# A change to a kernel

A Trainium2 kernel in raw Bass. Each change is traced through the code before it is run; then its result is given, and at the end why.

## The inputs

From the reference program:

~~~python
D_MODEL = 1024
BATCH = 1
SEQ = 512
DEPTH = 1
N_MIXERS = 2
N_HYENA_LAYERS = (DEPTH + N_MIXERS - 1) // N_MIXERS
N_NA_LAYERS = DEPTH // N_MIXERS
GRID_W = 64
RMS_EPS = 1e-6
HY_SHORT_CONV = 3
HY_EMB_DIM = 33
HY_N_BANDS = (HY_EMB_DIM - 1) // 2
HY_FILTER_WIDTH = 64
HY_FAST_DECAY_PCT = 0.3
HY_SLOW_DECAY_PCT = 1.5
HY_DECAY_TARGET = 1e-2
NA_HEADS = 16
NA_HEAD_DIM = D_MODEL // NA_HEADS
NA_KH = 8
NA_KW = 16
FFN_HIDDEN = -(-8 * D_MODEL // (3 * 256)) * 256
DEPTH_2 = 2
CHUNK = 64
N_MEM = 256
A_GROUPS = 4
A_GROUP_DIM = 128
A_WIDTH = A_GROUPS * A_GROUP_DIM
A_BLOCK = 128
FOX_HEADS = 8
FOX_HEAD_DIM = 64
FOX_WIDTH = FOX_HEADS * FOX_HEAD_DIM
Q_BLOCK = 128
POOL_WINDOWS = (2, 4, 8, 16)
POOL_GROUP_DIM = 128
POOL_WIDTH = len(POOL_WINDOWS) * POOL_GROUP_DIM
CONV_WIDTH = 512
CONV_K = 3
MIX_WIDTH = 1024
EVEN_IN = 2 * A_WIDTH + 3 * FOX_WIDTH + FOX_HEADS
ODD_IN = POOL_WIDTH + 3 * CONV_WIDTH
XA_HEADS = 4
XA_HEAD_DIM = 128
XA_WIDTH = XA_HEADS * XA_HEAD_DIM
def setup_inputs(seed=0):
    out = dict(first_inputs(seed))
    for name, value in second_inputs(seed + 1).items():
        if name != "x":
            out[name + "_2"] = value
    return out
def setup_inputs(seed=0):
    import zlib
    import numpy as np
    out = dict(_drawn_inputs(seed))
    spreads = {}
    factors = {'norm_ffn': 2.74,
     'hy_f_b1': 8.0,
     'hy_f_b2': 8.0,
     'hy_f_b3': 8.0,
     'hy_f_freq': 8.0,
     'g_xa_2': 8.0,
     'g_mem_2': 5.503,
     'xa_gq_2': 8.0,
     'xa_gk_2': 8.0,
     'e_g_qn_2': 6.017,
     'e_g_kn_2': 5.236,
     'o_s_pool_2': 2.932}
    for name, (base, spread) in spreads.items():
        noise = np.random.default_rng([zlib.crc32(name.encode()), seed]).standard_normal(out[name].shape)
        drawn = base * np.exp(spread * noise) if base else spread * noise
        out[name] = __import__('jax').numpy.asarray(drawn.astype(out[name].dtype))
    for name, factor in factors.items():
        out[name] = (out[name] * factor).astype(out[name].dtype)
    return out
~~~

## The kernel

This version passes the check below. Parts that the changes do not touch are left out, as marked.

~~~python
import math
from contextlib import ExitStack, contextmanager
import numpy as np
import concourse.bass as bass
from concourse import mybir
P = 128
T = 512
D = 1024
KT = D // P
TT = T // P
FF = -(-(8 * D) // (3 * 256)) * 256
FT = FF // P
M = 256
BLK = 2048
HALF_BLK = BLK // 2
BLK_HALVES = (slice(0, HALF_BLK), slice(HALF_BLK, BLK))
EPS = 1e-6
NEG = -1e30
HEADS, HD = 8, 64
XH, XD = 4, 128
CH = 64
MIXED_AT = 58 * 1024
# ... lines 23 to 31 left out
def param_columns():
    col, at = {}, 0
    for name, n in PARAM_A + PARAM_B:
        col[name] = at
        at += n
    for name in PARAM_64:
        col[name] = at
# ... lines 39 to 70 stand in the diff
    feat = np.concatenate([t[None, :], np.cos(arg), -np.sin(arg)]).astype(f32)[:, even_odd]
    n = even_odd.astype(f64)
    ang = math.pi * ((n[:, None] * (2.0 * np.arange(256) + 1.0)[None, :]) % (2 * NF)) / NF
    fwd = np.stack([np.cos(ang), -np.sin(ang)], 1).reshape(TT, P, 512).transpose(1, 0, 2).reshape(P, BLK)
    inv = np.stack([np.cos(ang.T), -np.sin(ang.T)]) * (2.0 / NF)
# ... lines 76 to 92 stand in the diff
        for j in range(2):
            if h + 1 < XH:
                order.append(("S", h + 1, j))
# ... lines 96 to 100 left out
class Count:
    def __init__(self, sem, step=1):
        self.sem, self.step, self.n, self.i, self.per = sem, step, 0, None, 0
    def value(self, back=0):
        v = self.step * (self.n - back)
        return v if self.i is None else self.i * (self.step * self.per) + v
    def next(self, k=1):
        self.n += k
        return self.value()
@contextmanager
def counted_loop(eng, trips, counts):
# ... lines 112 to 116 left out
    for c, per in counts.items():
        assert c.n - start[c] == per, (c.sem, c.n - start[c], per)
        c.i, c.n = None, c.n + per * (trips - 1)
def build(nc, ins, out):
# ... lines 121 to 123 left out
    AX = mybir.AxisListType
# ... lines 125 to 127 left out
    def at(name, shape, dtype=F32, offset=None):
        size = 4 * int(np.prod(shape[1:]))
        if offset is None:
            offset = base[0]
            base[0] = -(-(offset + size) // 32) * 32
        assert offset + size <= END, name
        return nc.alloc_sbuf_tensor_at(name, list(shape), dtype, offset=offset)
# ... lines 135 to 139 left out
    small = at("small", [P, 136])
# ... lines 141 to 146 left out
    a_at = base[0]
    a_hi = at("a_hi", [P, KT, T], F32R)
    a_lo = at("a_lo", [P, KT, T], F32R)
    tmp_at = base[0]
    tmp = [at(f"tmp{i}", [P, T]) for i in range(5)]
    rstd = at("rstd", [P, T])
    sumsq_at = base[0]
# ... lines 154 to 161 stand in the diff
    def par(name, k=0, rows=P):
        return param[0:rows, COL[name] + k:COL[name] + k + 1]
    ident = c("ident", P)
    def area(start=None):
        pos = [region if start is None else start]
        def put(name, shape, dtype=F32):
            t = at(name, shape, dtype, offset=pos[0])
            pos[0] += -(-4 * int(np.prod(shape[1:])) // 32) * 32
            return t
        return put, pos
    put, _ = area()
# ... lines 173 to 175 left out
    put, pos = area()
# ... lines 177 to 194 left out
    late_h, _ = area(h3_at)
# ... lines 196 to 203 left out
    net, _ = area(net_at)
# ... lines 205 to 213 left out
    for half, start in enumerate((a_at, eo_at)):
        y_lo_at = start + 8 * 4 * HALF
        y_hi.append(at(f"y_hi{half}", [P, 8, HALF], F32R, offset=start))
        y_lo.append(at(f"y_lo{half}", [P, 8, HALF], F32R, offset=y_lo_at))
        y_raw.append(at(f"y_raw{half}", [P, 8, HALF], offset=y_lo_at))
    put, _ = area()
# ... lines 220 to 248 stand in the diff
    m_hi = put("m_hi", [P, KT, M], F32R)
    m_lo = put("m_lo", [P, KT, M], F32R)
    k_tok = put("k_tok", [P, 2, T])
# ... lines 252 to 263 left out
    late_x, _ = area(mem_at)
    xo_hi = late_x("xo_hi", [P, XH, T], F32R)
    xo_lo = late_x("xo_lo", [P, XH, T], F32R)
    put, _ = area()
# ... lines 268 to 272 left out
    put, _ = area(region + MIXED_AT)
    yo_hi = put("yo_hi", [P, KT, T], F32R)
    yo_lo = put("yo_lo", [P, KT, T], F32R)
    put, _ = area()
    o_tok = put("o_tok", [P, TT, D])
    acc = ctx.enter_context(nc.psum_tensor("acc", [P, 4, 512], F32))
    aux = ctx.enter_context(nc.psum_tensor("aux", [P, 4, 512], F32))
    def sem(name):
        return ctx.enter_context(nc.semaphore(name))
    raw_ready = [sem(f"raw_ready{s}") for s in range(2)]
    raw_clear = sem("raw_clear")
    w_hi_ready = sem("w_hi_ready")
    w_lo_ready = sem("w_lo_ready")
    w_passed = sem("w_passed")
    acc_ready = sem("acc_ready")
    acc_free = sem("acc_free")
    aux_ready = sem("aux_ready")
    aux_free = sem("aux_free")
    act_input = sem("act_input")
    act_result = sem("act_result")
    act_step = sem("act_step")
    sine_ready = sem("sine_ready")
    tap_abs = sem("tap_abs")
    tap_sum = sem("tap_sum")
    eo_hi_ready = sem("eo_hi_ready")
    eo_ready = sem("eo_ready")
    y_hi_ready = sem("y_hi_ready")
    y_lo_ready = sem("y_lo_ready")
    pool_step = sem("pool_step")
    sq_ready = sem("sq_ready")
    pe_input = sem("pe_input")
    dve_step = sem("dve_step")
    out_done = sem("out_done")
    in_x = [sem(f"in_x{j}") for j in range(4)]
    in_ident, in_const, in_filter = sem("in_ident"), sem("in_const"), sem("in_filter")
# ... lines 308 to 314 stand in the diff
    assert DOWN[-1][1] == FT
    n_blocks = [0]
    block_outs = []
    mark, acc_mark = {}, {}
    def small_inputs(eng):
        r = 8
        for name, n in PARAM_A[1:] + PARAM_B:
# ... lines 322 to 324 left out
            dst, r0 = (row_a, r) if r < P else (row_b, r - P)
            eng.dma_start(dst[r0:r0 + n, :], a.rearrange("(r c) -> r c", c=P)).then_inc(in_param, 16)
# ... lines 327 to 332 left out
        for dst, name in ((fw1, "hy_f_w1"), (fw2, "hy_f_w2"), (fw3, "hy_f_w3")):
            eng.dma_start(dst[:, :], ins[name][0]).then_inc(in_filter, 16)
        eng.dma_start(feat[:, :], ins["const_feat"]).then_inc(in_filter, 16)
        eng.dma_start(ca[:, P:NCA], ins["const_a"][:, P:NCA]).then_inc(in_const, 16)
# ... lines 337 to 345 left out
    def _(pe):
        lo_seen, acc_freed, aux_freed = Count(w_lo_ready), Count(acc_free), Count(aux_free)
        inputs, squares = Count(pe_input), Count(sq_ready)
        n_acc, n_aux, scores = [0], [0], [0]
        def block_done(outs):
            block_outs.append(outs + scores[0] if outs else 0)
            if outs:
                scores[0] = 0
        def open_acc(name=None):
            acc_mark[name] = n_acc[0]
            if n_acc[0] >= 4:
                pe.wait_ge(acc_free, acc_freed.next())
            n_acc[0] += 1
            return acc[:, (n_acc[0] - 1) % 4, :]
        def open_aux(name=None):
            if n_aux[0] >= 4:
                pe.wait_ge(aux_free, aux_freed.next())
            mark[name] = n_aux[0]
            n_aux[0] += 1
            return aux[:, (n_aux[0] - 1) % 4, :]
        def aux_result(name):
            pe.wait_ge(aux_free, mark[name] + 1)
        def operand(k=1):
            pe.wait_ge(pe_input, inputs.next(k))
        def second_half():
            pe.wait_ge(w_lo_ready, lo_seen.next())
        def block_in(k, width, whole=False):
            pe.wait_ge(w_lo_ready, lo_seen.next(2 if whole else 1))
            s = len(block_outs) % 2
            return [w[s][:, 0:k * width].rearrange("p (k c) -> p k c", k=k) for w in (w_hi, w_lo)]
        def exact(o, l_hi, l_lo, r_hi, r_lo, start, stop):
            nc.tensor.matmul(o, l_hi, r_hi, start=start, stop=False)
            nc.tensor.matmul(o, l_hi, r_lo, start=False, stop=False)
            return nc.tensor.matmul(o, l_lo, r_hi, start=False, stop=stop)
        def acc_result(name):
            pe.wait_ge(acc_free, acc_mark[name] + 1)
        def wide_block(r_hi, r_lo, kt=KT, outs=2, between=None, wait_from=KT, n=T, rows=P, name=None,
                       inside=None):
            wh, wl = block_in(kt, rows * outs, whole=kt * rows * outs <= HALF_BLK)
            for o in range(outs):
                bank = open_acc((name, o))
                for k in range(kt):
                    if k >= wait_from and o == 0:
                        operand()
                    if inside and o == 1 and k == kt // 2:
                        inside()
                    if o == 0 and k * rows * outs == HALF_BLK:
                        second_half()
                    cs = slice(o * rows, (o + 1) * rows)
                    last = exact(bank[0:rows, 0:n], wh[:, k, cs], wl[:, k, cs], r_hi[:, k, 0:n], r_lo[:, k, 0:n],
                                 k == 0, k == kt - 1)
                last.then_inc(acc_ready, 1)
                if between and o == 0:
                    between()
            block_done(outs)
        def token_blocks(l_hi, l_lo, tiles, name=None, between=None):
            banks = []
            for b in range(2):
                wh, wl = block_in(4, 512)
                for t in range(tiles):
# ... lines 406 to 413 left out
                    if b == 1:
                        last.then_inc(acc_ready, 1)
# ... lines 416 to 420 left out
        def stats(sums=sumsq, wait=True):
            if wait:
                pe.wait_ge(acc_free, n_acc[0] - 2)
            bank = open_aux("stats")
            nc.tensor.matmul(bank, ones[:, :], sums[:, :], start=True, stop=True).then_inc(aux_ready, 1)
        def stats_columns(*sums):
            bank = open_aux("stats_columns")
            for j, s in enumerate(sums):
# ... lines 429 to 435 stand in the diff
                n = part.shape[0]
                last = nc.tensor.transpose(bank[:, j * P:j * P + n], part, ident[0:n, 0:n])
            last.then_inc(aux_ready, 1)
        def plain(name, l, r, rows=P, n=T):
            bank = open_aux(name)
            nc.tensor.matmul(bank[0:rows, 0:n], l, r, start=True, stop=True).then_inc(aux_ready, 1)
        def out_projection(r_hi, r_lo, ready=0, after_first=None):
            for j in range(4):
                wide_block(r_hi, r_lo, wait_from=ready if j == 0 else KT)
# ... lines 445 to 547 left out
        def swiglu():
            wide_block(a_hi, a_lo, inside=stats, wait_from=0)
# ... lines 550 to 556 left out
            for pair in range(4):
                banks = []
                for k0, k1 in DOWN:
                    wh, wl = block_in(k1 - k0, 256)
                    for o in range(2):
                        if k0 == 0:
                            banks.append(open_acc())
                        cs = slice(o * P, (o + 1) * P)
# ... lines 565 to 572 left out
                        if k1 == FT:
                            last.then_inc(acc_ready, 1)
                    if k1 != FT:
                        last.then_inc(w_passed, 1)
                    block_done(2 if k1 == FT else 0)
        swiglu()
        def even_stats():
# ... lines 580 to 585 stand in the diff
                last = nc.tensor.matmul(bank[:, t * P:(t + 1) * P], g_tok[:, t, g * P:(g + 1) * P], w_sp[:, g, :],
                                        start=True, stop=True)
            last.then_inc(aux_ready, 1)
        wide_block(a_hi, a_lo, inside=even_stats, wait_from=0)
        wide_block(a_hi, a_lo)
# ... lines 591 to 637 stand in the diff
                for m in range(2):
                    acc_result((("key", layer), m))
                    transposes(("key", layer, m), [k_tok[:, m, h * P:(h + 1) * P] for h in range(XH)])
            def query_columns():
                bank = open_aux("query_columns")
                for h in range(XH):
                    pe.wait_ge(sq_ready, squares.next())
# ... lines 645 to 650 left out
                last.then_inc(aux_ready, 1)
            aux_result(("mem", layer, 3))
            token_blocks(m_hi, m_lo, 2, name=("key", layer))
            wide_block(a_hi, a_lo, wait_from=0, name=("query", layer, 0))
# ... lines 655 to 688 left out
        wide_block(a_hi, a_lo, inside=stats, wait_from=0)
# ... lines 690 to 708 left out
    def _(dve):
        V = nc.vector
        acc_done, acc_read = Count(acc_ready), Count(acc_free)
        aux_done, aux_read = Count(aux_ready), Count(aux_free)
        to_act, from_act, to_pe, steps = Count(act_input), Count(act_result), Count(pe_input), Count(dve_step)
        n_acc, n_aux = [0], [0]
        exps = Count(exp_ready)
        taps_summed = Count(tap_sum)
        newest = [steps]
        def settle():
            if newest[0].n:
                dve.wait_ge(newest[0].sem, newest[0].value())
# ... lines 721 to 724 left out
        def step(ins):
            signal_with(ins, steps)
            settle()
        def for_act(ins):
            signal_with(ins, to_act)
        def for_pe(ins):
            signal_with(ins, to_pe)
        def acted(k=1):
            dve.wait_ge(act_result, from_act.next(k))
        def take_acc():
            settle()
            dve.wait_ge(acc_ready, acc_done.next())
            n_acc[0] += 1
            return acc[:, (n_acc[0] - 1) % 4, :]
        def free_acc(ins, again=False):
            signal_with(ins, acc_read)
            if again:
                settle()
        def take_aux():
            settle()
            dve.wait_ge(aux_ready, aux_done.next())
            n_aux[0] += 1
            return aux[:, (n_aux[0] - 1) % 4, :]
        def free_aux(ins, again=False):
            signal_with(ins, aux_read)
            if again:
                settle()
# ... lines 752 to 764 left out
        def root(dst, src, n, scratch, psum=True, last=step, eps=EPS):
            for j, ins in enumerate(inverse_root(dst, src, n, scratch, psum, eps)):
                (last if j == 2 else step)(ins)
# ... lines 768 to 770 left out
        def halve(hi, lo, src, last=for_pe):
            last(V.tensor_tensor(lo, src, hi.bitcast(F32), ALU.subtract))
# ... lines 773 to 783 left out
        def add_square(k, sums, square, last=None):
# ... lines 785 to 789 left out
        def residual(next_gain, after_second=None):
            add = lambda k, bank: V.tensor_tensor(x[:, k, :], x[:, k, :], bank, ALU.add)
            normed_sum(add, next_gain, after_second)
        def normed_sum(add, next_gain, after_second=None):
# ... lines 794 to 887 left out
        def signal_sums(in_acc, last=for_act):
# ... lines 889 to 919 left out
        for half in range(2):
# ... lines 921 to 933 left out
        signal_sums(True, last=step)
# ... lines 935 to 964 left out
        def final_residual():
            gains = slice(COL["norm_final"], COL["norm_final"] + KT), slice(COL["g_mix_2"], COL["g_mix_2"] + KT)
            step(V.tensor_tensor(small[:, 80:80 + KT], param[:, gains[0]], param[:, gains[1]], ALU.mult))
            late = []
# ... lines 969 to 982 left out
        rcol = small[:, 40:44]
        rms1 = tmp[4]
        s1, s12 = tmp[0][:, :], tmp[1][:, :]
# ... lines 986 to 992 stand in the diff
            acted()
        free_aux(V.tensor_copy(w_sp[:, :, :].rearrange("p g t -> p (g t)"), take_aux()), again=True)
        for_pe(V.memset(w_sp[CH:P, :, 0:CH], 0.0))
        root(rms1[:, :], rms1[:, :], D, NEWTON, psum=False)
        for k in range(KT):
# ... lines 998 to 1003 stand in the diff
            step(V.tensor_reduce(small[:, 56 + 4 * t:60 + 4 * t], tmp[2][:, :].rearrange("p (g c) -> p g c", g=4),
                                 axis=AX.X, op=ALU.add))
        root(tmp[3][:, 0:16], small[:, 56:72], P, (tmp[0][:, 0:16], tmp[1][:, 0:16]), psum=False)
        for t in range(TT):
            for g in range(4):
                v = g_tok[:, t, g * P:(g + 1) * P]
# ... lines 1010 to 1075 stand in the diff
            root(small[:, 20:22], small[:, 22:24], D, (small[:, 24:26], small[:, 26:28]), psum=False)
            for j in range(4):
                bank = take_aux()
# ... lines 1079 to 1085 left out
        def heads(ap):
            return ap.rearrange("p (h c) -> p h c", h=XH)
        def cross(layer):
# ... lines 1089 to 1091 left out
            banks = []
# ... lines 1093 to 1099 left out
            for m in range(2):
                scale = small[:, 32 + 4 * m:36 + 4 * m].rearrange("p (h one) -> p h one", one=1).to_broadcast([P, XH, P])
# ... lines 1102 to 1128 left out
            def normalize_pending():
                while pending:
                    h, j = pending.pop()
                    i = (2 * h + j) % 4
                    dve.wait_ge(exp_ready, exps.next())
                    ri = small[:, 16 + 2 * j:18 + 2 * j]
                    step(V.reciprocal(ri, small[:, 8 + 2 * i:10 + 2 * i]))
                    V.tensor_scalar(xp[i][:, 0, :], xp[i][:, 0, :], ri[:, 0:1], None, ALU.mult)
                    free_acc(V.tensor_scalar(xp[i][:, 1, :], xp[i][:, 1, :], ri[:, 1:2], None, ALU.mult))
# ... lines 1138 to 1178 left out
            step(V.tensor_tensor(pooled[g][:, 0:16], src[:, 16:32], c("invcnt", 16, 16 * g), ALU.mult))
# ... lines 1180 to 1217 left out
    def _(act):
        S = nc.scalar
        evac, results, steps, inputs = Count(acc_free), Count(act_result), Count(act_step), Count(act_input)
        outs_done, passed = Count(acc_ready), Count(w_passed)
        raw = [Count(r, 16) for r in raw_ready]
        n_split = [0]
        def split_next():
            b = n_split[0]
            if b >= len(block_outs):
                return
            act.wait_ge(raw_ready[b % 2], raw[b % 2].next())
            if b >= 2:
                outs = block_outs[b - 2]
                if outs:
                    act.wait_ge(acc_ready, outs_done.next(outs))
                else:
                    act.wait_ge(w_passed, passed.next())
            for half in BLK_HALVES:
                S.activation(w_hi[b % 2][:, half], w_raw[b % 2][:, half], ACT.Copy).then_inc(w_hi_ready, 1)
            n_split[0] += 1
        def result(ins):
            ins.then_inc(act_result, 1)
        def step(ins):
            ins.then_inc(act_step, 1)
            act.wait_ge(act_step, steps.next())
        def given(k=1):
            act.wait_ge(act_input, inputs.next(k))
        def evacuated(k=1):
            act.wait_ge(acc_free, evac.next(k))
        def new_x(k, gain, also=None):
# ... lines 1248 to 1254 left out
        def residual(gain, blocks=4, per=2, after_second=None):
# ... lines 1256 to 1377 left out
        for half in range(2):
# ... lines 1379 to 1409 left out
            S.activation(tmp[k % 2][:, :], x[:, k, :], ACT.Square, scale=par("norm_final", k))
        swiglu(lambda k: new_x(k, small[:, 80 + k:81 + k], also=final_square))
        for dst, src in ((w_sp[:, :, :], ins["e_w_s_2"][0].rearrange("g t s -> t g s")),
# ... lines 1413 to 1419 stand in the diff
            if i % 2:
                split_next()
            evacuated()
            result(S.activation(u_t[:, i, :], tmp[i % 2][:, :], ACT.Gelu_apprx_tanh))
        split_next()
        for t in range(TT):
            if t == TT - 1:
                split_next()
# ... lines 1428 to 1462 stand in the diff
            act.wait_ge(in_mem[layer], 16)
            for m in range(2):
                ins_ = S.activation(xq_hi[:, 2 * m:2 * m + 2, :].rearrange("p a b -> p (a b)"), mem[:, m, :], ACT.Square,
                                    accum_out=small[:, 22 + m:23 + m])
            result(ins_)
            for j in range(4):
                n = mark[("mem", layer, j)]
                act.wait_ge(aux_ready, n + 1)
                for e in range(2):
                    k = 2 * j + e
                    ins_ = S.activation(m_hi[:, k, :], aux[:, n % 4, e * M:(e + 1) * M], ACT.Copy,
                                        scale=par("g_mem_2", 8 * layer + k))
# ... lines 1475 to 1477 left out
        def cross(layer):
            def acc_bank(name):
                n = acc_mark[name]
                act.wait_ge(acc_ready, n + 1)
                return acc[:, n % 4, :]
            def aux_bank(name):
                n = mark[name]
                act.wait_ge(aux_ready, n + 1)
                return aux[:, n % 4, :]
            def query(i):
                bank = acc_bank((("query", layer, i // 2), i % 2))
                S.activation(sq_xq[:, i, :], bank, ACT.Square).then_inc(sq_ready, 1)
# ... lines 1490 to 1606 left out
    def _(sp):
# ... lines 1608 to 1619 left out
        def wide(w, c0, width=256, k0=0, k1=KT):
            load(rows(w)[:, k0:k1, c0:c0 + width], k1 - k0)
        def token(w, c0):
            for b in range(2):
                wide(w, c0, 512, 4 * b, 4 * b + 4)
# ... lines 1625 to 1658 left out
            wide(ins["hy_w_out"][0], 256 * j)
        swiglu(ins["ffn_w_gate"][0], ins["ffn_w_up"][0], ins["ffn_w_down"][0])
        w = ins["e_w_in_2"][0]
        for c0 in (0, 256):
            wide(w, c0)
        token(w, 512)
        for c0 in (1024, 1280, 1536, 1792):
            wide(w, c0)
        wide(w, 2560, 8)
        token(w, 2048)
        for j in range(4):
            wide(ins["e_w_out_2"][0], 256 * j)
        cross(0)
        swiglu(ins["w_gate_2"][0], ins["w_up_2"][0], ins["w_down_2"][0])
        w = ins["o_w_in_2"][0]
        for c0 in (0, 256):
# ... lines 1675 to 1683 left out
        for k in range(KT):
            sp.wait_ge(aux_free, mark[("out", k)] + 1)
# ... lines 1686 to 1689 left out
def kernel(**inputs):
# ... lines 1691 to 1695 left out
    arrays, ins = {}, {}
    given = {n: _np.ascontiguousarray(a) for n, a in inputs.items() if not n.startswith("na_")}
    for name, a in {**given, **shape_constants()}.items():
        arrays[f"in_{name}"] = a
        ins[name] = nc.dram_tensor(f"in_{name}", a.shape, _mybir.dt.from_np(a.dtype), kind="ExternalInput").ap()
# ... lines 1701 to 1704 left out
~~~

## The check

Each version is built for the chip and then run in the instruction-level simulator with its race detector on. The run must end, and the outputs must be finite and agree with the reference within bounds. A version can fail by a data race, a semaphore race, a deadlock, NaN or inf, wrong values, a read of memory that it has not written, or a refusal by the build. The simulator fills memory that was never written with NaN and refuses most reads of bytes that still belong to an earlier tile. The race detector takes semaphore waits and drains, with what follows from them, as order. Queue order serves between TensorE's matmuls and transposes, except in the row-tile case below; on another engine it does not order a compute instruction's write after an earlier compute instruction's read, whatever the distance. It also counts as data races, when nothing orders them, two engines on one PSUM bank and 32-partition quadrant, reads included; two matmuls from different row tiles of one tiling mode into one bank and quadrant; and two Pool instructions in which different Q7 cores both read or both write the same 16 partitions, the cores being counted from each operand's start partition. A wait on an engine's compute instruction covers its earlier compute instructions. Most reads of SBUF or PSUM bytes last written under another tensor's name are refused, padding included.

## Change 1, to the kernel above

~~~diff
--- before.py
+++ after.py
@@ -39,32 +39,22 @@
         at += 1
     return col, at
 COL, NCOL = param_columns()
-CA = {"ident": 0, "mask": 128, "hsel": 256, "xsel": 384, "invcnt": 400, "negt": 464}
-NCA = 468
+CA = {"ident": 0, "mask": 128, "invcnt": 256, "negt": 320}
+NCA = 324
 def shape_constants():
     f32, f64 = np.float32, np.float64
     p = np.arange(P)
     a = np.zeros((P, NCA), f32)
     a[:, 0:128] = np.eye(P)
     a[:, 128:256] = np.where(p[None, :] <= p[:, None], 0.0, NEG)
-    for i in range(8):
-        a[:64, 256 + 16 * i + 2 * i] = 1.0
-        a[64:, 256 + 16 * i + 2 * i + 1] = 1.0
-    for i in range(4):
-        a[:, 384 + 4 * i + i] = 1.0
     for g, w in enumerate((2, 4, 8, 16)):
-        a[:, 400 + 16 * g:416 + 16 * g] = (1.0 / np.minimum(np.arange(16) + 1, w)).astype(f32)
+        a[:, 256 + 16 * g:272 + 16 * g] = (1.0 / np.minimum(np.arange(16) + 1, w)).astype(f32)
     even_odd = np.concatenate([np.arange(0, T, 2), np.arange(1, T, 2)])
     t = np.linspace(0.0, 1.0, T, dtype=f32)
     for n in range(TT):
-        a[:, 464 + n] = -t[even_odd[n * P:(n + 1) * P]]
-    b = np.zeros((16, 2560), f32)
-    for i in range(8):
-        b[2 * i, 128 * i:128 * i + 64] = 1.0
-        b[2 * i + 1, 128 * i + 64:128 * i + 128] = 1.0
-        b[i, 1024 + 128 * i:1152 + 128 * i] = 1.0
-    for i in range(4):
-        b[i, 2048 + 128 * i:2176 + 128 * i] = 1.0
+        a[:, 320 + n] = -t[even_odd[n * P:(n + 1) * P]]
+    b = np.zeros((40, HEADS), f32)
+    b[0:HEADS] = b[32:32 + HEADS] = np.eye(HEADS)
     w = f32(2.0 * math.pi) * np.arange(T, dtype=f32) / f32(T)
     bands = np.linspace(1e-4, 15, 16, dtype=f32)
     arg = bands[:, None] * w[None, :]
@@ -76,17 +66,19 @@
     inv = inv.reshape(4, P, T).transpose(1, 0, 2).reshape(P, BLK)
     return {"const_a": a, "const_b": b, "const_feat": feat,
             "const_fwd": np.ascontiguousarray(fwd, f32), "const_inv": np.ascontiguousarray(inv, f32)}
-def interleave(heads, tiles):
-    order = [("S", 0, j) for j in range(tiles)]
-    for h in range(heads):
-        for j in range(tiles):
-            order.append(("T", h, j))
-            if h + 1 < heads:
-                order.append(("S", h + 1, j))
-        order.append(("O", h, 0))
+TAPS_AFTER = {2: (0, 0), 3: (0, 1), 4: (0, 2), 5: (0, 3), 7: (1, 0), 8: (1, 1), 9: (1, 2), 10: (1, 3)}
+PAIRS = HEADS // 2
+def fox_steps(late):
+    order = [("S", 0, qt) for qt in range(TT)]
+    for p in range(PAIRS):
+        for qt in range(TT):
+            step = [("T", p, qt)]
+            if p + 1 < PAIRS:
+                step.insert(0 if late else 1, ("S", p + 1, qt))
+            order += step
+        order.append(("O", p, 0))
     return order
-TAPS_AFTER = {2: (0, 0), 3: (0, 1), 4: (0, 2), 5: (0, 3), 7: (1, 0), 8: (1, 1), 9: (1, 2), 10: (1, 3)}
-FOX_ORDER = interleave(HEADS, TT)
+FOX_PE, FOX_DVE = fox_steps(False), fox_steps(True)
 def cross_steps():
     order = [("S", 0, 0), ("S", 0, 1)]
     for h in range(XH):
@@ -154,8 +146,7 @@
     sumsq = at("sumsq", [P, T])
     sq_at = base[0]
     sq = at("sq", [P, T])
-    decay_hi = at("decay_hi", [8, T], F32R, offset=sumsq_at)
-    decay_lo = at("decay_lo", [8, T], F32R, offset=sq_at)
+    decay_r = at("decay_r", [40, T], F32R, offset=sumsq_at)
     region = base[0]
     def c(name, n, lo=0):
         return ca[:, CA[name] + lo:CA[name] + lo + n]
@@ -220,29 +211,41 @@
     h_hi = put("h_hi", [P, FT, T], F32R)
     h_lo = put("h_lo", [P, FT, T], F32R)
     put, pos = area()
-    q_t = put("q_t", [P, 4, T])
-    k_t = put("k_t", [P, 4, T])
-    v_tok = put("v_tok", [P, TT, T])
-    u_at = pos[0]
     u_t = put("u_t", [P, 4, T])
     g_tok = put("g_tok", [P, TT, T])
-    w_sp = put("w_sp", [P, 4, P])
-    gv_bc = put("gv_bc", [P, T])
-    bs_bc = put("bs_bc", [P, 4, P])
-    cb_e = put("const_b_even", [16, 1024])
-    sel_r = put("sel_r", [8, 1024], F32R)
+    late, _ = area()
+    k_hi = late("k_hi", [P, 4, T], F32R)
+    k_lo = late("k_lo", [P, 4, T], F32R)
+    q_hi = put("q_hi", [P, 4, T], F32R)
+    q_lo = put("q_lo", [P, 4, T], F32R)
+    v_at = pos[0]
+    v_hi = put("v_hi", [P, TT, PAIRS, 3 * HD], F32R)
+    v_lo = put("v_lo", [P, TT, PAIRS, 3 * HD], F32R)
+    late, _ = area(v_at)
+    q_raw = late("q_raw", [P, TT, T])
+    k_raw = late("k_raw", [P, TT, T])
+    sel_r = put("sel_r", [40, HEADS], F32R)
     ident_r = put("ident_r", [P, P], F32R)
     mask_r = put("mask_r", [P, P], F32R)
     assert pos[0] <= region + MIXED_AT
     put, pos = area(region + MIXED_AT)
-    sq_at_q, sq_at_k = pos[0] + 8192, pos[0] + 16384 + 8192
+    late, _ = area(pos[0] + 8192)
+    w_sp = late("w_sp", [P, 4, P])
+    gv_bc = late("gv_bc", [P, T])
+    bs_bc = late("bs_bc", [P, 4, P])
+    late, _ = area(pos[0] + 16384 + 8192)
+    sel_raw = late("sel_raw", [40, HEADS])
     ye_hi = put("ye_hi", [P, KT, T], F32R)
     ye_lo = put("ye_lo", [P, KT, T], F32R)
-    sq_q = at("sq_q", [P, 4, T], offset=sq_at_q)
-    sq_k = at("sq_k", [P, 4, T], offset=sq_at_k)
-    late, _ = area(u_at)
-    pt_e = late("pt_e", [P, TT, T])
-    prob_e = [late(f"prob_e{i}", [P, P * (i + 1)]) for i in range(TT)]
+    late, _ = area(tmp_at)
+    def by_pair(ap):
+        return ap.rearrange("p (i j d) -> p i j d", i=PAIRS, j=2)
+    def one_of_pair(v, t, j):
+        return v[:, t, :, P * j:P * j + HD]
+    prob_e = [[late(f"prob_e{j}{i}", [P, P * (i + 1)]) for i in range(TT)] for j in range(2)]
+    late, _ = area(a_at)
+    pt_hi = late("pt_hi", [P, 2, TT, T], F32R)
+    pt_lo = late("pt_lo", [P, 2, TT, T], F32R)
     put, pos = area()
     mem_at = pos[0]
     mem = put("mem", [P, 2, D])
@@ -308,7 +311,7 @@
     in_gain, in_param = sem("in_gain"), sem("in_param")
     in_half = [sem(f"in_half{h}") for h in range(2)]
     in_even, in_pool = sem("in_even"), sem("in_pool")
-    in_x_again, in_sel = sem("in_x_again"), sem("in_sel")
+    in_x_again = sem("in_x_again")
     in_mem = [sem(f"in_mem{n}") for n in range(2)]
     exp_ready = sem("exp_ready")
     DOWN = [(0, 8), (8, 15), (15, 22)]
@@ -429,7 +432,7 @@
                 for t in range(TT):
                     last = nc.tensor.matmul(bank[:, TT * j + t:TT * j + t + 1], s[:, t * P:(t + 1) * P], ones[:, 0:1],
                                             start=True, stop=True)
-            last.then_inc(aux_ready, 1)
+            last.then_inc(aux_ready, 2)
         def transposes(name, parts):
             bank = open_aux(name)
             for j, part in enumerate(parts):
@@ -580,6 +583,7 @@
             stats()
             stats(tmp[4], wait=False)
             stats_columns(sumsq, tmp[4])
+            open_aux("spare")
         def gmlp(g):
             bank = open_aux(("gmlp", g))
             for t in range(TT):
@@ -591,47 +595,56 @@
         pe.wait_ge(in_even, 16 * 5)
         transposes("w_sp", [w_sp[:, g, :] for g in range(4)])
         token_blocks(a_hi, a_lo, TT)
-        for _ in range(2):
-            wide_block(a_hi, a_lo)
+        token_blocks(a_hi, a_lo, TT, name="q")
         operand(2)
         for g in range(4):
             gmlp(g)
-        for _ in range(2):
-            wide_block(a_hi, a_lo)
-        bank = open_aux("qk_stats")
-        for i in range(8):
-            pe.wait_ge(sq_ready, squares.next())
-            last = nc.tensor.matmul(bank[0:16, :], c("hsel", 16, 16 * i), (sq_q if i < 4 else sq_k)[:, i % 4, :],
-                                    start=i == 0, stop=i == 7)
-        last.then_inc(aux_ready, 1)
-        wide_block(a_hi, a_lo, outs=1, rows=8)
-        token_blocks(a_hi, a_lo, TT)
+        def head_transposes(name, raw):
+            acc_result((name, TT - 1))
+            for i in range(PAIRS):
+                transposes((name, i), [raw[:, t, i * P:(i + 1) * P] for t in range(TT)])
+        token_blocks(a_hi, a_lo, TT, name="k", between=lambda: head_transposes("q", q_raw))
+        wh, wl = block_in(KT, 8, whole=True)
+        bank = open_acc("f")
+        open_acc("f spare")
+        for k in range(KT):
+            last = exact(bank[0:8, :], wh[:, k, :], wl[:, k, :], a_hi[:, k, :], a_lo[:, k, :], k == 0, k == KT - 1)
+        last.then_inc(acc_ready, 2)
+        block_done(2)
+        token_blocks(a_hi, a_lo, TT, name="v", between=lambda: head_transposes("k", k_raw))
         operand(5)
-        for i in (0, 4, 1, 5, 2, 6, 3, 7):
-            plain(("head_scale", i), cb_e[0:16, P * i:P * (i + 1)], tmp[4][0:16, :])
-        for what, h, qt in FOX_ORDER:
-            i, rows = h // 2, slice(64 * (h % 2), 64 * (h % 2) + 64)
+        aux_result(("k", PAIRS - 1))
+        assert n_acc[0] % 2 == 0 and n_aux[0] % 2 == 0
+        for what, p, qt in FOX_PE:
+            n = P * (qt + 1)
             if what == "S":
-                if qt == 0:
-                    aux_result(("head_scale", 4 + i))
-                bank = open_acc(("S", h, qt))
-                scores[0] += 1
-                n = P * (qt + 1)
-                nc.tensor.matmul(bank[:, 0:n], q_t[rows, i, qt * P:n], k_t[rows, i, 0:n], start=True, stop=False)
-                nc.tensor.matmul(bank[:, qt * P:n], ident_r[:, :], mask_r[:, :], start=False, stop=False)
-                sel = sel_r[0:8, P * h:P * (h + 1)]
-                nc.tensor.matmul(bank[:, 0:n], sel, decay_hi[0:8, 0:n], start=False, stop=False)
-                nc.tensor.matmul(bank[:, 0:n], sel, decay_lo[0:8, 0:n], start=False, stop=True).then_inc(acc_ready, 1)
+                banks = [open_acc(("S", p, qt, j)) for j in range(2)]
+                scores[0] += 2
+                for l, r in ((q_hi, k_hi), (q_hi, k_lo), (q_lo, k_hi)):
+                    for j in range(2):
+                        rows = slice(HD * j, HD * (j + 1))
+                        nc.tensor.matmul(banks[j][:, 0:n], l[rows, p, qt * P:n], r[rows, p, 0:n],
+                                         start=l is q_hi and r is k_hi, stop=False)
+                for j in range(2):
+                    nc.tensor.matmul(banks[j][:, qt * P:n], ident_r[:, :], mask_r[:, :], start=False, stop=False)
+                    h = 2 * p + j
+                    nc.tensor.matmul(banks[j][:, 0:n], sel_r[0:40, h:h + 1].to_broadcast([40, P]), decay_r[0:40, 0:n],
+                                     start=False, stop=True).then_inc(acc_ready, 1)
             elif what == "T":
-                acc_result(("S", h, qt))
-                transposes(("T", h, qt), [prob_e[qt][:, kt * P:(kt + 1) * P] for kt in range(qt + 1)])
+                acc_result(("S", p, qt, 1))
+                for j in range(2):
+                    transposes(("T", p, qt, j), [prob_e[j][qt][:, kt * P:(kt + 1) * P] for kt in range(qt + 1)])
             else:
-                aux_result(("T", h, TT - 1))
-                bank = open_aux(("O", h))
-                for kt in range(TT):
-                    last = nc.tensor.matmul(bank[:, kt * P:T], v_tok[:, kt, i * P:(i + 1) * P], pt_e[:, kt, kt * P:T],
-                                            start=kt == 0, stop=kt == TT - 1)
-                last.then_inc(aux_ready, 1)
+                aux_result(("T", p, TT - 1, 1))
+                if p == 0:
+                    acc_result(("v", TT - 1))
+                for j in range(2):
+                    cs = slice(HD * j, HD * j + P)
+                    bank = open_aux(("O", p, j))
+                    for kt in range(TT):
+                        last = exact(bank[:, kt * P:T], v_hi[:, kt, p, cs], v_lo[:, kt, p, cs],
+                                     pt_hi[:, j, kt, kt * P:T], pt_lo[:, j, kt, kt * P:T], kt == 0, kt == TT - 1)
+                    last.then_inc(aux_ready, 1)
         out_projection(ye_hi, ye_lo, ready=4, after_first=lambda: memory_transposes(0))
         def cross(layer):
             def key_transposes():
@@ -986,7 +999,13 @@
         free_aux(V.tensor_copy(s1, take_aux()), again=True)
         free_aux(V.scalar_tensor_tensor(s12, s1, EPS, take_aux(), ALU.mult, ALU.add), again=True)
         root(rstd[:, :], s12, D, NEWTON, psum=False, eps=EPS * EPS)
-        free_aux(V.tensor_copy(small[:, 44:52], take_aux()[:, 0:8]), again=True)
+        bank = take_aux()
+        take_aux()
+        ins = V.tensor_copy(small[:, 44:52], bank[:, 0:8])
+        ins.then_inc(aux_free, 2)
+        aux_read.next(2)
+        newest[0] = aux_read
+        settle()
         step(V.tensor_copy(rms1[:, :], s1))
         for i in range(4):
             free_acc(V.tensor_tensor(tmp[i % 2][:, :], take_acc(), rstd[:, :], ALU.mult))
@@ -998,6 +1017,8 @@
             step(V.scalar_tensor_tensor(x[:, k, :], x[:, k, :], par("norm_final", k), rms1[:, :], ALU.mult, ALU.mult))
         step(V.scalar_tensor_tensor(small[:, 48:52], small[:, 44:48], EPS, small[:, 48:52], ALU.mult, ALU.add))
         root(rcol, small[:, 48:52], D, (small[:, 52:56], small[:, 56:60]), psum=False, eps=EPS * EPS)
+        eps_of = small[:, 76:80]
+        step(V.tensor_scalar(eps_of, small[:, 48:52], EPS / D, EPS * EPS * EPS, ALU.mult, ALU.add))
         for t in range(TT):
             free_acc(V.tensor_scalar(tmp[t % 2][:, :], take_acc(), rcol[:, t:t + 1], None, ALU.mult))
             acted()
@@ -1010,66 +1031,98 @@
                 ins = V.scalar_tensor_tensor(v, v, tmp[3][:, 4 * t + g:4 * t + g + 1], gv_bc[:, g * P:(g + 1) * P],
                                              ALU.mult, ALU.mult)
         for_pe(ins)
-        for i in range(4):
-            free_acc(V.tensor_tensor(q_t[:, i, :], take_acc(), rstd[:, :], ALU.mult))
+        def by_head(ap):
+            return ap.rearrange("p (h d) -> p h d", h=HEADS)
+        def normalized_heads(raw):
+            sums, mult, half, square = [tmp[4][:, 32 * i:32 * (i + 1)] for i in range(4)]
+            banks = []
+            for first, end in ((0, 3), (3, 4)):
+                for t in range(first, end):
+                    banks.append(take_acc())
+                    acted()
+                    step(V.tensor_reduce(sums[:, 8 * t:8 * t + 8], by_head(tmp[t][:, :]), axis=AX.X, op=ALU.add))
+                cs = slice(8 * first, 8 * end)
+                by_time = sums[:, cs].rearrange("p (t h) -> p t h", h=HEADS)
+                step(V.scalar_tensor_tensor(by_time, by_time, 1.0 / HD,
+                                            eps_of[:, first:end].rearrange("p (t one) -> p t one", one=1)
+                                            .to_broadcast([P, end - first, HEADS]), ALU.mult, ALU.add))
+                root(mult[:, cs], sums[:, cs], 1, (half[:, cs], square[:, cs]), psum=False, eps=0.0)
+                for t in range(first, end):
+                    scale = mult[:, 8 * t:8 * t + 8].rearrange("p (h one) -> p h one", one=1).to_broadcast([P, HEADS, HD])
+                    free_acc(V.tensor_tensor(by_head(raw[:, t, :]), by_head(banks[t]), scale, ALU.mult))
+        def heads_low(hi, lo, gain):
+            for i in range(PAIRS):
+                bank = take_aux()
+                acted()
+                free_aux(V.scalar_tensor_tensor(lo[:, i, :], bank, gain, hi[:, i, :].bitcast(F32), ALU.mult, ALU.subtract))
+        step(V.tensor_scalar(small[:, 1:2], par("e_g_qn_2"), HD ** -0.5, None, ALU.mult))
+        normalized_heads(q_raw)
         for g in range(4):
-            t0, t1 = tmp[0][:, :], tmp[1][:, :]
-            free_aux(V.tensor_tensor(t0.rearrange("p (n t) -> p n t", n=TT), take_aux().rearrange("p (n t) -> p n t", n=TT),
-                                     bs_bc[:, g:g + 1, :].to_broadcast([P, TT, P]), ALU.add), again=True)
-            for_act(V.tensor_tensor(t1, t0, u_t[:, g, :], ALU.mult))
+            bank = take_aux()
+            step(V.tensor_tensor(bank.rearrange("p (n t) -> p n t", n=TT), bank.rearrange("p (n t) -> p n t", n=TT),
+                                 bs_bc[:, g:g + 1, :].to_broadcast([P, TT, P]), ALU.add))
+            for_act(V.tensor_tensor(u_t[:, g, :], bank, u_t[:, g, :], ALU.mult))
             acted()
-            halve(ye_hi[:, g, :], ye_lo[:, g, :], t1)
-        for i in range(4):
-            free_acc(V.tensor_tensor(k_t[:, i, :], take_acc(), rstd[:, :], ALU.mult))
-        root(tmp[4][0:16, :], take_aux()[0:16, :], HD, (tmp[2][0:16, :], tmp[3][0:16, :]), last=for_pe)
+            free_aux(V.tensor_tensor(ye_lo[:, g, :], u_t[:, g, :], ye_hi[:, g, :].bitcast(F32), ALU.subtract))
+        heads_low(q_hi, q_lo, small[:, 1:2])
+        normalized_heads(k_raw)
         f0, f1, f2, one = [t[0:8, :] for t in tmp[0:4]]
-        free_acc(V.tensor_tensor(f0, take_acc()[0:8, :], rstd[0:8, :], ALU.mult), again=True)
+        take_acc()
+        f_bank = acc[:, (n_acc[0] - 1) % 4, :]
+        take_acc()
+        ins = V.tensor_tensor(f0, f_bank[0:8, :], rstd[0:8, :], ALU.mult)
+        ins.then_inc(acc_free, 2)
+        acc_read.next(2)
+        newest[0] = acc_read
+        settle()
         for_act(V.tensor_scalar(f0, f0, small[0:8, 0:1], None, ALU.add))
         step(V.memset(one, 1.0))
+        step(V.memset(decay_r[:, :].bitcast(F32), 0.0))
         acted()
         step(V.scalar_tensor_tensor(f0, f0, 0.0, f2, ALU.min, ALU.subtract))
         step(V.tensor_tensor_scan(f1, one, f0, 0.0, ALU.mult, ALU.add))
-        step(V.tensor_scalar(decay_hi[:, :], f1, -1.0, None, ALU.mult))
-        for_act(V.scalar_tensor_tensor(decay_lo[:, :], f1, -1.0, decay_hi[:, :].bitcast(F32), ALU.mult, ALU.subtract))
+        step(V.tensor_scalar(decay_r[0:8, :], f1, -1.0, None, ALU.mult))
+        step(V.scalar_tensor_tensor(decay_r[32:40, :], f1, -1.0, decay_r[0:8, :].bitcast(F32), ALU.mult, ALU.subtract))
         step(V.tensor_copy(ident_r[:, :], ident))
         step(V.tensor_copy(mask_r[:, :], c("mask", P)))
-        step(V.tensor_scalar(small[:, 1:2], par("e_g_qn_2"), HD ** -0.5, None, ALU.mult))
-        dve.wait_ge(in_sel, 32)
-        for j in range(2):
-            step(V.tensor_copy(sel_r[:, j * T:(j + 1) * T], tmp[2 + j][0:8, :]))
+        for_pe(V.tensor_copy(sel_r[:, :], sel_raw[:, :]))
+        heads_low(k_hi, k_lo, par("e_g_kn_2"))
+        for t, value in ((v_hi, 1.0), (v_lo, 0.0)):
+            step(V.memset(t[:, :, :, HD:2 * HD].bitcast(F32), value))
         for t in range(TT):
-            free_acc(V.tensor_scalar(v_tok[:, t, :], take_acc(), rcol[:, t:t + 1], None, ALU.mult))
-        for i in range(4):
-            for dst, gain in ((q_t, small[:, 1:2]), (k_t, par("e_g_kn_2"))):
-                free_aux(V.scalar_tensor_tensor(dst[:, i, :], dst[:, i, :], gain, take_aux(), ALU.mult, ALU.mult))
-        pending = []
-        def normalize_pending():
-            while pending:
-                qt = pending.pop()
-                acted()
-                step(V.reciprocal(small[:, 16 + qt:17 + qt], small[:, 12 + qt:13 + qt]))
-                free_acc(V.tensor_scalar(prob_e[qt][:, :], prob_e[qt][:, :], small[:, 16 + qt:17 + qt], None, ALU.mult))
-        for what, h, qt in FOX_ORDER:
+            bank = take_acc()
+            acted()
+            for j in range(2):
+                ins = V.scalar_tensor_tensor(one_of_pair(v_lo, t, j), by_pair(bank)[:, :, j, :], rcol[:, t:t + 1],
+                                             one_of_pair(v_hi, t, j).bitcast(F32), ALU.mult, ALU.subtract)
+            free_acc(ins)
+        def two_banks(take):
+            take()
+            n = (n_acc if take is take_acc else n_aux)[0] - 1
+            take()
+            return (acc if take is take_acc else aux)[:, n % 4:n % 4 + 2, :]
+        for what, p, qt in FOX_DVE:
             n = P * (qt + 1)
             if what == "S":
-                bank = take_acc()
-                for_act(V.tensor_reduce(small[:, 8 + qt:9 + qt], bank[:, 0:n], axis=AX.X, op=ALU.max, negate=True))
-                normalize_pending()
-                pending.append(qt)
-                if h == 0 and qt == TT - 1:
-                    normalize_pending()
+                banks = two_banks(take_acc)
+                acc_read.next(2)
+                for_act(V.tensor_reduce(small[:, 8 + 2 * qt:10 + 2 * qt], banks[:, :, 0:n], axis=AX.X, op=ALU.max, negate=True))
             elif what == "T":
-                bank = take_aux()
-                free_aux(V.tensor_copy(pt_e[:, 0:qt + 1, qt * P:n], bank[:, 0:n].rearrange("p (k q) -> p k q", k=qt + 1)))
+                banks = two_banks(take_aux)
+                acted()
+                for j in range(2):
+                    to = slice(0, qt + 1), slice(qt * P, n)
+                    ins = V.tensor_tensor(pt_lo[:, j, to[0], to[1]], banks[:, j, 0:n].rearrange("p (k q) -> p k q", k=qt + 1),
+                                          pt_hi[:, j, to[0], to[1]].bitcast(F32), ALU.subtract)
+                    free_aux(ins)
             else:
-                normalize_pending()
-                bank = take_aux()
-                pair = tmp[(h // 2) % 2]
-                rows = slice(64 * (h % 2), 64 * (h % 2) + 64)
-                free_aux(V.tensor_copy(pair[rows, :], bank[rows, :]), again=True)
-                if h % 2:
-                    step(V.tensor_copy(ye_hi[:, 4 + h // 2, :], pair[:, :]))
-                    halve(ye_hi[:, 4 + h // 2, :], ye_lo[:, 4 + h // 2, :], pair[:, :])
+                for j in range(2):
+                    bank = take_aux()
+                    o_rows, s_rows = [slice(HD * r, HD * (r + 1)) for r in (j, 1 - j)]
+                    step(V.reciprocal(rstd[o_rows, :], bank[s_rows, :]))
+                    free_aux(V.tensor_tensor(sq[o_rows, :], bank[o_rows, :], rstd[o_rows, :], ALU.mult))
+                acted()
+                halve(ye_hi[:, 4 + p, :], ye_lo[:, 4 + p, :], sq[:, :])
         def memory(layer):
             acted()
             step(V.tensor_scalar(small[:, 28:30], small[:, 22:24], EPS / D, EPS * EPS, ALU.mult, ALU.add))
@@ -1413,7 +1466,7 @@
                          (gv_bc[:, :], ins["e_g_v_2"].to_broadcast([P, T])),
                          (bs_bc[:, :, :].rearrange("p g t -> p (g t)"),
                           ins["e_b_s_2"].rearrange("a g t -> a (g t)").to_broadcast([P, T])),
-                         (cb_e[:, :], ins["const_b"][:, 0:1024]),
+                         (sel_raw[:, :], ins["const_b"]),
                          (small[0:8, 0:1], ins["e_b_f_2"].rearrange("a h -> h a"))):
             act.dma_start(dst, src).then_inc(in_even, 16)
         for i in range(4):
@@ -1428,35 +1481,61 @@
             evacuated()
             step(S.activation(g_tok[:, t, :], tmp[t % 2][:, :], ACT.Gelu_apprx_tanh))
             result(S.activation(tmp[2][:, :], g_tok[:, t, :], ACT.Square))
-        def squares(dst, src):
-            for i in range(4):
-                if i % 2:
-                    split_next()
-                evacuated()
-                S.activation(dst[:, i, :], src[:, i, :], ACT.Square).then_inc(sq_ready, 1)
-        squares(sq_q, q_t)
+        def raw_squares(name):
+            split_next()
+            for t in range(TT):
+                n = acc_mark[(name, t)]
+                act.wait_ge(acc_ready, n + 1)
+                result(S.activation(tmp[t][:, :], acc[:, n % 4, :], ACT.Square))
+            evac.next(TT)
+            split_next()
+        def heads_high(name, hi, gain):
+            for i in range(PAIRS):
+                n = mark[(name, i)]
+                act.wait_ge(aux_ready, n + 1)
+                result(S.activation(hi[:, i, :], aux[:, n % 4, :], ACT.Copy, scale=gain))
+        raw_squares("q")
         for g in range(4):
             given()
-            result(S.activation(ye_hi[:, g, :], tmp[1][:, :], ACT.Copy))
-        squares(sq_k, k_t)
+            result(S.activation(ye_hi[:, g, :], u_t[:, g, :], ACT.Copy))
+        heads_high("q", q_hi, small[:, 1:2])
+        raw_squares("k")
         split_next()
-        evac.next()
+        evac.next(2)
         given()
         step(S.activation(tmp[1][0:8, :], tmp[0][0:8, :], ACT.Abs))
         step(S.activation(tmp[2][0:8, :], tmp[1][0:8, :], ACT.Exp, scale=-1.0))
         result(S.activation(tmp[2][0:8, :], tmp[2][0:8, :], ACT.Ln, bias=1.0))
-        given()
-        for j in range(2):
-            act.dma_start(tmp[2 + j][0:8, :], ins["const_b"][0:8, 1024 + j * T:1024 + (j + 1) * T]).then_inc(in_sel, 16)
-        for _ in range(2):
-            split_next()
-        evac.next(4)
-        for what, h, qt in FOX_ORDER:
+        split_next()
+        heads_high("k", k_hi, par("e_g_kn_2"))
+        for t in range(TT):
+            n = acc_mark[("v", t)]
+            act.wait_ge(acc_ready, n + 1)
+            for j in range(2):
+                ins_ = S.activation(one_of_pair(v_hi, t, j), by_pair(acc[:, n % 4, :])[:, :, j, :], ACT.Copy,
+                                    scale=small[:, 40 + t:41 + t])
+            result(ins_)
+        evac.next(TT)
+        split_next()
+        for what, p, qt in FOX_PE:
+            n = P * (qt + 1)
             if what == "S":
                 given()
-                evac.next()
-                result(S.activation(prob_e[qt][:, :], acc[:, acc_mark[("S", h, qt)] % 4, 0:P * (qt + 1)], ACT.Exp,
-                                    bias=small[:, 8 + qt:9 + qt], accum_out=small[:, 12 + qt:13 + qt]))
+                for j in range(2):
+                    evac.next()
+                    bank = acc[:, acc_mark[("S", p, qt, j)] % 4, 0:n]
+                    S.activation(prob_e[j][qt][:, :], bank, ACT.Exp, bias=small[:, 8 + 2 * qt + j:9 + 2 * qt + j])\
+                        .then_inc(acc_free, 1)
+            elif what == "T":
+                m = mark[("T", p, qt, 0)]
+                act.wait_ge(aux_ready, m + 2)
+                for j in range(2):
+                    ins_ = S.activation(pt_hi[:, j, 0:qt + 1, qt * P:n],
+                                        aux[:, (m + j) % 4, 0:n].rearrange("p (k q) -> p k q", k=qt + 1), ACT.Copy)
+                result(ins_)
+            else:
+                act.wait_ge(aux_free, mark[("O", p, 1)] + 1)
+                result(S.activation(ye_hi[:, 4 + p, :], sq[:, :], ACT.Copy))
         def load_memory(layer):
             act.dma_start(mem[:, :, :], ins["mem_2"][0].rearrange("(m p) d -> p m d", p=P)).then_inc(in_mem[layer], 16)
         def memory(layer):
~~~

### Trace

1. Hunks in order.
- Constants: `CA` loses `hsel` and `xsel`; `const_b` becomes [40, 8]; `fox_steps` gives `FOX_PE` and `FOX_DVE`.
- `decay_r` [40, T] sits at `sumsq_at`.
- Layout: `u_t` and `g_tok` at the region start with `k_hi`/`k_lo` over them; new `q_hi`/`q_lo`, `v_hi`/`v_lo`; `q_raw`/`k_raw` over v; `w_sp`, `gv_bc`, `bs_bc`, `sel_raw` inside ye; `prob_e` over `tmp`; `pt_hi`/`pt_lo` over `a_hi`/`a_lo`.
- `in_sel` goes away. `stats_columns` adds 2 to `aux_ready`, with a spare bank.
- PE: q and k become `token_blocks`; f takes two banks; fox runs in head pairs.
- DVE: `eps_of`, `normalized_heads`, `heads_low`, in-place gmlp, fox in pairs.
- ACT: `sel_raw` load, `raw_squares`, `heads_high`, v high parts, fox.
- SP: no hunk.

2. Space. `u_t` 8192 + `g_tok` 8192 + q 16384 = 32768. v is 4·4·192·4 = 12288 twice, reaching 57344. `sel_r` 32, `ident_r` 512 and `mask_r` 512 reach 58400, under 59392. `prob_e` takes 2·(512+1024+1536+2048) = 10240 B, exactly five `tmp` tiles. `pt_hi` is 16384 B, as is `a_hi`. The layout fits.

3. Spare banks. PE opens "spare" after the +2 on `aux_ready`; DVE takes twice and adds 2 to `aux_free`. Counts agree. The f block adds 2 to `acc_ready`, with `block_done(2)` and `evac.next(2)`, and DVE adds 2 to `acc_free`. They match. The Trainium skill's overview lists compute semaphores as stepping by 1; nothing printed shows a refusal of 2. The parity of the earlier bank counts lies in lines left out.

4. Row tiles. For j = 1, `q_hi[64:128]` is row tile 64 of the 64-row mode and writes banks[1]; later `sel_r[0:40]` has K = 40, row tile 0 of that mode, into the same bank. Are they unordered? The full 128-row `ident_r` matmul on `banks[j]` stands between them. It is not a row tile of that mode, so queue order ties it to both sides. This probably closes, though it is delicate.

5. Fox handshakes, first trips. PE runs S(0,0..3), T(0,0), S(1,0). DVE runs S(0,0..3), S(1,0), T(0,0). PE's T(0,2) needs the aux banks of T(0,0), which DVE frees after S(1,0); S(1,0) precedes it on PE. O(0) needs T(0,3), freed after S(1,3), also earlier on PE. At the last pair no S follows, so DVE and PE orders coincide. ACT results are T, T, T, T, O per pair, consumed by DVE in that order. There is no cycle.

6. Fox memory. ACT rewrites `prob_e[j][qt]` for p+1 after `act.wait_ge(aux_ready, m + 2)` on T(p, qt), so the reads are done. `pt_hi` for p+1 waits on transposes that PE issues after O(p). DVE rewrites the maxima in `small[:, 8+2*qt:...]` after S(p+1, qt) is ready, which follows `acc_result(("S", p, qt, 1))`. `sq` is rewritten after `acted()` and the settle in `take_aux`. In O, j = 1 reads sums from partitions 0 to 63 and outputs from 64 to 127, matching v columns 64:192. These hold.

7. Overlays. `k_hi` over `u_t` waits on k transposes, which follow the DVE normalisation of k, itself after the gmlp reads. `v_hi` over the raw tiles waits on v's `acc_ready`, after the k transposes if `between` sits inside the token blocks; those lines are left out. `decay_r` rows 8 to 31 get the memset zero.

8. `raw_squares("q")` writes `tmp[0]` to `tmp[3]`. Who read those last, and does ACT wait for it? ACT's g loop ends with `result(S.activation(tmp[2][:, :], g_tok[:, t, :], ACT.Square))` at t = 3. DVE at t = 3 does `free_acc(V.tensor_scalar(tmp[t % 2]...))`, then `acted()`, then the `tensor_reduce` of `tmp[2]` into `small[:, 68:72]`. After that comes `root(tmp[3][:, 0:16], ..., (tmp[0][:, 0:16], tmp[1][:, 0:16]))`, then sixteen multiplies whose scalar is `tmp[3][:, 4 * t + g:...]`, then `for_pe(ins)`.

ACT next meets `raw_squares`. Its `split_next` waits on `raw_ready` and on PE's `acc_ready` or `w_passed`; the loop waits `act.wait_ge(acc_ready, n + 1)` for q's bank. No `given()` and no `evacuated()` stand there; `evac.next(TT)` only counts.

9. Does q's `acc_ready` carry the DVE's reads through PE? `open_acc` for q bank t waits for the bank four earlier, which is g bank t. For t = 3 that is the `free_acc` of g's fourth `tensor_scalar`, before the reduce, before `root`, before the multiplies. PE's `operand(2)`, which would wait for the multiplies, comes after `token_blocks(a_hi, a_lo, TT, name="q")`. The printed parts of `token_blocks` show no pe_input wait; two stretches of it are left out.

So the ACT write of `tmp[2]` at q t = 2 is unordered with the DVE reduce of `tmp[2]`. The write of `tmp[0]` is unordered with root's scratch, and the write of `tmp[3]` with the multiplies that read it. In the earlier version ACT wrote `sq_q` here, so this hazard is new. The architecture page of the Trainium skill says engines run in parallel and synchronise only through semaphores. This is a data race.

10. Is the same true for k? `tmp[0..2]` are squared again only when q banks 0 to 2 are freed, after their reduces; `tmp[3]` likewise. Those close.

11. Weights. PE's q now views a block as `block_in(4, 512)`. SP still runs `for c0 in (1024, 1280, 1536, 1792): wide(w, c0)`, which loads 8 row tiles by 256 columns. Slot k = 0, columns 256 to 511, then holds row tile 1. Block sizes are equal, so nothing stalls, but q and k become products of mismatched rows: finite and wrong. The order v after f still agrees with `wide(w, 2560, 8)` and `token(w, 2048)`.

12. Weighing. Two faults stand: unordered reuse of `tmp` between ACT and DVE, and the SP loads that keep the old block shape for q and k. The second would show in the final comparison; the first is met while q's squares run, and depends on no timing, since no chain of waits joins the two sides. The forecast is a data race on `tmp`, with wrong values behind it.

Verdict before the run: it fails with a data race (chance of passing: 3 in 100).

### Result

The version failed with a data race.

~~~text
RaceCondition: Single-core race (core 0)
WRITE(tmp0_62) without proper synchronization with prior op READ(tmp0_62) which is DVE instruction #488, but this WRITE is only synchronized with DVE instructions through #477.
Prior Instruction I-8239 : DVE TensorTensor wait:S[dve_step]>=206 out=[dt.float32@tmp1_63_set:[[512, 128], [1, 16]]] in=[dt.float32@tmp1_63_set:[[512, 128], [1, 16]], dt.float32@tmp0_62_set:[[512, 128], [1, 16]]] op=AluOpType.mult  update:S[dve_step]++1
Current Instruction I-10737 : ACT Activation wait:S[acc_ready]>=117 out=[dt.float32@tmp0_62_set:[[512, 128], [1, 512]]] in=[dt.float32@acc_set:[[2048, 128], [1, 512]], 0, 1, 0] func=ActivationFunctionType.Square  update:S[act_result]++1
~~~

## Trying a fix

Steps 8 and 9 found it: ACT's I-10737 is q's first square into `tmp[0]`; DVE's #488 is `root` reading that scratch. ACT needs one `act_input` wait. Step 11's loads need mending too, and `operand(5)`, since only the `sel_r` copy still signals `pe_input` there.

~~~diff
--- before.py
+++ after.py
@@ -613,5 +613,5 @@
         block_done(2)
         token_blocks(a_hi, a_lo, TT, name="v", between=lambda: head_transposes("k", k_raw))
-        operand(5)
+        operand(1)
         aux_result(("k", PAIRS - 1))
         assert n_acc[0] % 2 == 0 and n_aux[0] % 2 == 0
@@ -1056,5 +1056,5 @@
                 acted()
                 free_aux(V.scalar_tensor_tensor(lo[:, i, :], bank, gain, hi[:, i, :].bitcast(F32), ALU.mult, ALU.subtract))
-        step(V.tensor_scalar(small[:, 1:2], par("e_g_qn_2"), HD ** -0.5, None, ALU.mult))
+        for_act(V.tensor_scalar(small[:, 1:2], par("e_g_qn_2"), HD ** -0.5, None, ALU.mult))
         normalized_heads(q_raw)
         for g in range(4):
@@ -1495,4 +1495,5 @@
                 act.wait_ge(aux_ready, n + 1)
                 result(S.activation(hi[:, i, :], aux[:, n % 4, :], ACT.Copy, scale=gain))
+        given()
         raw_squares("q")
         for g in range(4):
@@ -1742,6 +1743,6 @@
             wide(w, c0)
         token(w, 512)
-        for c0 in (1024, 1280, 1536, 1792):
-            wide(w, c0)
+        for c0 in (1024, 1536):
+            token(w, c0)
         wide(w, 2560, 8)
         token(w, 2048)
~~~

The gain's signal follows root and the sixteen multiplies, so `given()` orders every read of `tmp` before the squares; DVE needs nothing later from ACT to reach it. Signals and waits on `act_input` each grow by one. Two token loads keep four blocks. `operand(1)` averts a deadlock: the next four `pe_input` signals come from fox. The risks left are the K = 40 row tile and likely details of `token_blocks`. Chance of passing: 77 in 100.

The patched version failed with a data race.

~~~text
PsumBankConflict: PSUM bank conflict (core 0): PE WRITE(acc) and the earlier PE WRITE(acc) both use PSUM bank 3, partitions 0-31, and nothing orders them: the earlier instruction is PE instruction #3436 and engine PE is only synchronized with PE instructions through #3406. PSUM collision: two Tensor Engine matmuls from different row tiles (stationary operands at SBUF partitions 64 and 0, tiling mode 64x128) write the same PSUM bank quadrant (partitions 0-127 and 0-127) without ordering. The PE array runs different row tiles of one tiling mode concurrently; on trn2 this is NRT error 1004 (PSUM_COLLISION) at 4 or more fp32 columns per matmul and silently wrong sums at 1-2 columns. Order the two with a semaphore wait, or put them on different banks. (neuron-cc's scheduler fences such pairs, in a pass concourse does not run; Tile serializes the accesses to each PSUM bank.)
[cut]
~~~

### A second try, on top of the first

The first try's fault is gone: the run passes q's squares and now shows one it hid, which step 4 wrongly closed. The message, cut at its end, names two PE writes to bank 3 of `acc` in mode 64x128, with stationary operands at partitions 64 and 0. For j = 1, `l[rows, p, qt * P:n]` starts at 64; the `sel_r` operand starts at 0, and its K = 40 rounds up to 64 rows. The `ident_r` matmul between them is no wait, so it orders neither: PE is synchronized only through #3406, before #3436. Merging the two decay matmuls into one of K = 40 set it off. The decay matmul must leave that mode. Zero rows up to 128 keep it merged, use all row tiles as `ident_r` does, and need no wait.

~~~diff
--- before.py
+++ after.py
@@ -54,5 +54,5 @@
     for n in range(TT):
         a[:, 320 + n] = -t[even_odd[n * P:(n + 1) * P]]
-    b = np.zeros((40, HEADS), f32)
+    b = np.zeros((P, HEADS), f32)
     b[0:HEADS] = b[32:32 + HEADS] = np.eye(HEADS)
     w = f32(2.0 * math.pi) * np.arange(T, dtype=f32) / f32(T)
@@ -147,5 +147,5 @@
     sq_at = base[0]
     sq = at("sq", [P, T])
-    decay_r = at("decay_r", [40, T], F32R, offset=sumsq_at)
+    decay_r = at("decay_r", [P, T], F32R, offset=sumsq_at)
     region = base[0]
     def c(name, n, lo=0):
@@ -225,5 +225,5 @@
     q_raw = late("q_raw", [P, TT, T])
     k_raw = late("k_raw", [P, TT, T])
-    sel_r = put("sel_r", [40, HEADS], F32R)
+    sel_r = put("sel_r", [P, HEADS], F32R)
     ident_r = put("ident_r", [P, P], F32R)
     mask_r = put("mask_r", [P, P], F32R)
@@ -235,5 +235,5 @@
     bs_bc = late("bs_bc", [P, 4, P])
     late, _ = area(pos[0] + 16384 + 8192)
-    sel_raw = late("sel_raw", [40, HEADS])
+    sel_raw = late("sel_raw", [P, HEADS])
     ye_hi = put("ye_hi", [P, KT, T], F32R)
     ye_lo = put("ye_lo", [P, KT, T], F32R)
@@ -629,5 +629,5 @@
                     nc.tensor.matmul(banks[j][:, qt * P:n], ident_r[:, :], mask_r[:, :], start=False, stop=False)
                     h = 2 * p + j
-                    nc.tensor.matmul(banks[j][:, 0:n], sel_r[0:40, h:h + 1].to_broadcast([40, P]), decay_r[0:40, 0:n],
+                    nc.tensor.matmul(banks[j][:, 0:n], sel_r[:, h:h + 1].to_broadcast([P, P]), decay_r[:, 0:n],
                                      start=False, stop=True).then_inc(acc_ready, 1)
             elif what == "T":
~~~

With K = 128 no score bank gets two row tiles of the 64-row mode: even banks take only tile 0, odd banks only tile 64, and the full matmuls follow in queue order. The added rows of `decay_r` and `sel_r` are zero, so sums stay; bytes per partition and all counts are unchanged, and `sumsq` already spans 128 partitions. What remains is a later fault in fox or the projection that this collision hid. Chance of passing: 82 in 100.

The patched version passed the check.

The run confirms that the patches together pass, though not on a chip. They cure both races and keep the head pairs. ACT gives up starting q's squares beside `root` and DVE's multiplies. "The decay matmul must leave that mode" is too strong: a wait, or row tile 64 for j = 1, would also do. `operand(1)` and the two `token` loads were not tested alone.

## Why change 1 failed

The deciding rule for `tmp` is the one that step 9 cites. The older kernel's squares wrote `sq_q`, not `tmp`, and stood behind `evacuated()` on DVE's q copies, which follow `root` in DVE's program. A chip has the same hazard; whether timing would expose it is not run.

The second fault has its rule on the PSUM page of the Trainium skill: two row tiles of one tiling mode may not write one bank and quadrant at the same time. Queue order does not serve there, and in the check a full-array matmul between the two supplies no order. Earlier, each decay matmul had K = 8, which fits a 32-row tile, so it did not share the 64-row mode with the score matmuls before it.

The trace in hindsight. The forecast was right. Steps 8 and 9 decided it; step 9 leaned on left-out stretches of `token_blocks`, and the message bears it out.

Step 4 is wrong: that "queue order ties it to both sides" does not, in the check, order the two row tiles of one mode with each other, and the second run failed there.

Step 5, "There is no cycle", is false by the code. `operand(5)` needs five `for_pe` signals after `operand(2)`, but before fox only `sel_r`'s copy gives one: gmlp's four `halve` calls and the old `root(..., last=for_pe)` are gone. PE would hang; the patched version makes it `operand(1)`.

Step 11's block-shape fault is real by the code, and the patched version loads q and k with `token`. No run showed either of these two faults. Step 12, "Two faults stand", should read four. Step 3's doubt about bank parity falls away: `assert n_acc[0] % 2 == 0 and n_aux[0] % 2 == 0` stands before fox, and the version was built and run.

To carry over. When an engine comes to write a shared scratch buffer at a new point, trace its wait back to the last reader on the other engine, because a bank-free signal covers only what precedes it there. When `for_pe` calls are removed, recount the matching `operand` wait. When a matmul's K or start partition changes, check which row-tile mode it enters and what else writes its bank.
